# A change to a kernel

A Trainium2 kernel in Tile. Each change is traced through the code before it is run; then its result is given, and at the end why.

## The reference

~~~python
import jax, jax.numpy as jnp
from jax import lax
import numpy as np
D_MODEL = 2048
BATCH = 1
SEQ = 256
DEPTH = 1
DEC_BATCH = 8
DEC_SEQ = 8
PAST_LEN = 2048
PAGE_SIZE = 128
N_HEADS = 4
D_QK = D_MODEL // 2
D_V = D_MODEL
DK_HEAD = D_QK // N_HEADS
DV_HEAD = D_V // N_HEADS
GATE_RANK = 16
GATE_NORMALIZER = 16
CHUNK = 16
D_POOL = D_MODEL // 2
POOL_GROUPS = 4
POOL_WINDOWS = (2, 4, 8, 16)
POOL_BUF = 15
POOL_IN_G = D_POOL // POOL_GROUPS
POOL_OUT_G = D_MODEL // POOL_GROUPS
N_IN = 2 * D_QK + 2 * D_V + D_POOL + 2 * D_MODEL + GATE_RANK
D_FF = ((8 * D_MODEL + 3 * 256 - 1) // (3 * 256)) * 256
EPS = 1e-6
kernel_name = "gla_pool_hybrid_adaln_decode_step"
def _rmsnorm(x, g):
    xf = x.astype(jnp.float32)
    y = xf * lax.rsqrt(jnp.mean(xf * xf, axis=-1, keepdims=True) + EPS)
    return (y * g.astype(jnp.float32)).astype(x.dtype)
def _gla(q, k, v, loga, s0):
    B, L, H, _ = q.shape
    n = -(-L // CHUNK)
    pad = n * CHUNK - L
    def prep(a):
        a = jnp.pad(a.astype(jnp.float32), ((0, 0), (0, pad), (0, 0), (0, 0)))
        return a.reshape(B, n, CHUNK, H, a.shape[-1]).transpose(1, 0, 3, 2, 4)
    q, k, v, loga = prep(q), prep(k), prep(v), prep(loga)
    b = jnp.cumsum(loga, axis=3)
    b_last = b[:, :, :, -1:, :]
    qe = q * jnp.exp(b)
    ke = k * jnp.exp(-b)
    kd = k * jnp.exp(b_last - b)
    decay = jnp.exp(b_last[:, :, :, 0, :])
    mask = jnp.tril(jnp.ones((CHUNK, CHUNK), dtype=bool))
    att = jnp.where(mask, jnp.einsum('nbhcd,nbhsd->nbhcs', qe, ke), 0.0)
    o_intra = jnp.einsum('nbhcs,nbhse->nbhce', att, v)
    def step(s, inp):
        qe_n, kd_n, v_n, dec_n = inp
        o = jnp.einsum('bhcd,bhde->bhce', qe_n, s)
        s = dec_n[..., None] * s + jnp.einsum('bhcd,bhce->bhde', kd_n, v_n)
        return s, o
    s_fin, o_inter = lax.scan(step, s0.astype(jnp.float32), (qe, kd, v, decay))
    o = (o_intra + o_inter).transpose(1, 0, 3, 2, 4).reshape(B, n * CHUNK, H, DV_HEAD)[:, :L]
    return o, s_fin
def _pool(u_ext, pos0, w_pool, pool_scale):
    B, T, _ = u_ext.shape
    L = T - POOL_BUF
    uf = u_ext.astype(jnp.float32).reshape(B, T, POOL_GROUPS, POOL_IN_G)
    cs = jnp.concatenate([jnp.zeros((B, 1, POOL_GROUPS, POOL_IN_G), jnp.float32),
                          jnp.cumsum(uf, axis=1)], axis=1)
    end = cs[:, POOL_BUF + 1:]
    u_new = uf[:, POOL_BUF:]
    pos = pos0 + jnp.arange(L)
    outs = []
    for g, w in enumerate(POOL_WINDOWS):
        start = cs[:, POOL_BUF + 1 - w: POOL_BUF + 1 - w + L, g]
        cnt = jnp.minimum(pos + 1, w).astype(jnp.float32)[None, :, None]
        outs.append((end[:, :, g] - start) / cnt - u_new[:, :, g])
    d = jnp.stack(outs, axis=2).astype(u_ext.dtype)
    y = jnp.einsum('blgi,gio->blgo', d, w_pool).reshape(B, L, D_MODEL)
    return y * pool_scale
def _layer(x, c, s0, buf0, pos0, w_ada, b_ada, norm1_g, w_in, w_a2, b_a, gla_norm_g,
           w_pool, pool_scale, w_o, norm2_g, w_gu, w_down):
    B, L, _ = x.shape
    mod = jax.nn.silu(c) @ w_ada + b_ada
    sh1, sc1, g1, sh2, sc2, g2 = [m[:, None, :] for m in jnp.split(mod, 6, axis=-1)]
    h = _rmsnorm(x, norm1_g) * (1 + sc1) + sh1
    p = h @ w_in
    sizes = [D_QK, D_QK, D_V, D_V, D_POOL, D_MODEL, D_MODEL]
    idx = [int(i) for i in np.cumsum(sizes)]
    q, k, v, og, u, ga, gb, alr = jnp.split(p, idx, axis=-1)
    gk = alr @ w_a2 + b_a
    loga = jax.nn.log_sigmoid(gk.astype(jnp.float32)) / GATE_NORMALIZER
    q = q.reshape(B, L, N_HEADS, DK_HEAD) * (DK_HEAD ** -0.5)
    k = k.reshape(B, L, N_HEADS, DK_HEAD)
    v = v.reshape(B, L, N_HEADS, DV_HEAD)
    o, s_new = _gla(q, k, v, loga.reshape(B, L, N_HEADS, DK_HEAD), s0)
    o = _rmsnorm(o, gla_norm_g).reshape(B, L, D_V).astype(x.dtype)
    y_a = o * jax.nn.silu(og)
    u_ext = jnp.concatenate([buf0.astype(u.dtype), u], axis=1)
    y_b = _pool(u_ext, pos0, w_pool, pool_scale)
    buf_new = u_ext[:, -POOL_BUF:]
    merged = jax.nn.sigmoid(ga) * y_a + jax.nn.sigmoid(gb) * y_b
    x = x + g1 * (merged @ w_o)
    h2 = _rmsnorm(x, norm2_g) * (1 + sc2) + sh2
    gate, up = jnp.split(h2 @ w_gu, 2, axis=-1)
    x = x + g2 * ((jax.nn.silu(gate) * up) @ w_down)
    return x, s_new, buf_new
def setup_inputs(seed: int = 0) -> dict:
    key = jax.random.key(seed)
    ks = jax.random.split(key, 24)
    f32 = jnp.float32
    nrm = lambda k, s, sc: jax.random.normal(k, s, f32) * sc
    return {
        "x_prompt": nrm(ks[0], (BATCH, SEQ, D_MODEL), 1.0),
        "x_sample": nrm(ks[1], (DEC_BATCH, DEC_SEQ, D_MODEL), 1.0),
        "state_gla": nrm(ks[2], (DEPTH, DEC_BATCH, N_HEADS, DK_HEAD, DV_HEAD), 1.0),
        "state_pool": nrm(ks[3], (DEPTH, DEC_BATCH, POOL_BUF, D_POOL), 1.0),
        "c_prompt": nrm(ks[4], (BATCH, D_MODEL), 1.0),
        "c_sample": nrm(ks[5], (DEC_BATCH, D_MODEL), 1.0),
        "w_ada": nrm(ks[6], (DEPTH, D_MODEL, 6 * D_MODEL), 0.5 * D_MODEL ** -0.5),
        "b_ada": nrm(ks[7], (DEPTH, 6 * D_MODEL), 0.02),
        "norm1_g": 1.0 + nrm(ks[8], (DEPTH, D_MODEL), 0.1),
        "w_in": nrm(ks[9], (DEPTH, D_MODEL, N_IN), D_MODEL ** -0.5),
        "w_a2": nrm(ks[10], (DEPTH, GATE_RANK, D_QK), GATE_RANK ** -0.5),
        "b_a": nrm(ks[11], (DEPTH, D_QK), 0.1),
        "gla_norm_g": 1.0 + nrm(ks[12], (DEPTH, DV_HEAD), 0.1),
        "w_pool": nrm(ks[13], (DEPTH, POOL_GROUPS, POOL_IN_G, POOL_OUT_G), POOL_IN_G ** -0.5),
        "pool_scale": 1.0 + nrm(ks[14], (DEPTH, D_MODEL), 0.1),
        "w_o": nrm(ks[15], (DEPTH, D_MODEL, D_MODEL), D_MODEL ** -0.5),
        "norm2_g": 1.0 + nrm(ks[16], (DEPTH, D_MODEL), 0.1),
        "w_gu": nrm(ks[17], (DEPTH, D_MODEL, 2 * D_FF), D_MODEL ** -0.5),
        "w_down": nrm(ks[18], (DEPTH, D_FF, D_MODEL), D_FF ** -0.5),
        "final_norm_g": 1.0 + nrm(ks[19], (D_MODEL,), 0.1),
    }
def reference(x_prompt, x_sample, state_gla, state_pool, c_prompt, c_sample,
              w_ada, b_ada, norm1_g, w_in, w_a2, b_a, gla_norm_g, w_pool, pool_scale,
              w_o, norm2_g, w_gu, w_down, final_norm_g):
    xp, xs = x_prompt, x_sample
    gla_p, pool_p, gla_s, pool_s = [], [], [], []
    for l in range(DEPTH):
        lw = (w_ada[l], b_ada[l], norm1_g[l], w_in[l], w_a2[l], b_a[l], gla_norm_g[l],
              w_pool[l], pool_scale[l], w_o[l], norm2_g[l], w_gu[l], w_down[l])
        s0_p = jnp.zeros((BATCH, N_HEADS, DK_HEAD, DV_HEAD), jnp.float32)
        buf0_p = jnp.zeros((BATCH, POOL_BUF, D_POOL), xp.dtype)
        xp, s_p, b_p = _layer(xp, c_prompt, s0_p, buf0_p, 0, *lw)
        xs, s_s, b_s = _layer(xs, c_sample, state_gla[l], state_pool[l], PAST_LEN, *lw)
        gla_p.append(s_p)
        pool_p.append(b_p)
        gla_s.append(s_s)
        pool_s.append(b_s)
    y_prompt = _rmsnorm(xp, final_norm_g)
    y_sample = _rmsnorm(xs, final_norm_g)
    return (y_prompt, y_sample, jnp.stack(gla_p), jnp.stack(pool_p), jnp.stack(gla_s), jnp.stack(pool_s))
_drawn_inputs = setup_inputs
def setup_inputs(seed=0):
    import zlib
    import numpy as np
    out = dict(_drawn_inputs(seed))
    spreads = {}
    factors = {'gla_norm_g': 5.246, 'pool_scale': 3.734}
    for name, (base, spread) in spreads.items():
        noise = np.random.default_rng([zlib.crc32(name.encode()), seed]).standard_normal(out[name].shape)
        drawn = base * np.exp(spread * noise) if base else spread * noise
        out[name] = __import__('jax').numpy.asarray(drawn.astype(out[name].dtype))
    for name, factor in factors.items():
        out[name] = (out[name] * factor).astype(out[name].dtype)
    return out
~~~

## The kernel

This version passes the check below. Parts that the changes do not touch are left out, as marked.

~~~python
from contextlib import ExitStack, nullcontext
import numpy as np
import concourse.bacc as _bacc
import concourse.bass as bass
import concourse.tile as tile
from concourse import mybir
from concourse.masks import make_identity
from concourse.bass_utils import run_bass_kernel_spmd
F32 = mybir.dt.float32
F32R = mybir.dt.float32r
I32 = mybir.dt.int32
AF = mybir.ActivationFunctionType
# ... lines 13 to 16 left out
P = 128
TP, NB, LS = 256, 8, 8
TS = NB * LS
T = TP + TS
D = 2048
KT = D // P
FF = 5632
FT = FF // P
H, DK, DV = 4, 256, 512
WINDOWS = (2, 4, 8, 16)
PB = 15
# ... lines 28 to 32 left out
WB = 4
AB = 3
SLICES = ((0, 2), (2, 4), (4, 6), (6, 8), (8, 12), (12, 16))
def shape_constants():
# ... lines 37 to 46 left out
    after = (s > c).astype(np.float32)
# ... lines 48 to 69 left out
def body(tc, A):
    nc = tc.nc
    ctx = ExitStack()
    cp = ctx.enter_context(tc.tile_pool(name="cp", bufs=1))
    wp = ctx.enter_context(tc.tile_pool(name="wp", bufs=3))
# ... lines 75 to 81 left out
    def nm(s):
        uid[0] += 1
        return "%s_%d" % (s, uid[0])
    def misc():
        return pmisc.tile([P, 512], F32, tag="m", name=nm("pm"))
    V, S, G, PE = nc.vector, nc.scalar, nc.gpsimd, nc.tensor
# ... lines 88 to 91 left out
        S.activation(out, in_, AF.Ln, scale=scale, bias=epst)
        S.activation(out, out, AF.Exp, scale=-0.5)
    cst = cp.tile([P, 2 * P + 64], F32, name="cst")
    msk = cp.tile([P, 2 * P], I32, name="msk")
    ident = cst[:, 0:P]
    ones = cst[:, P:2 * P]
# ... lines 98 to 101 left out
    epst = cp.tile([P, 1], F32, name="epst")
    V.memset(epst, EPS)
    onet = cp.tile([P, 1], F32, name="onet")
    V.memset(onet, 1.0)
    mod = cp.tile([P, 6 * KT, 9], F32, name="mod")
    scT = cp.tile([P, KT, 32], F32, name="scT")
    bada = cp.tile([P, 6 * KT], F32, name="bada")
    vec = cp.tile([P, 4 * KT + 4], F32, name="vec")
    N1G, N2G, FG, PSC, GNG = vec[:, 0:16], vec[:, 16:32], vec[:, 32:48], vec[:, 48:64], vec[:, 64:68]
    alr = cp.tile([P, 3 * P], F32, name="alr")
# ... lines 112 to 119 stand in the diff
            more.reverse()
            if more[0] is not None:
                pool, bufs = more[0], 2
        t = (pool or wp).tile([P, nk, nn], F32, tag=tag, bufs=bufs, name=nm("raw"))
        last_raw[:] = [nc.sync.dma_start(t, src).ins]
        return t
    def split(raw):
        n = raw.shape[2]
        hi = wp.tile([P, 512 // n, n], F32R, tag="whi", bufs=WB, name=nm("whi"))
        lo = wp.tile([P, 512 // n, n], F32R, tag="wlo", bufs=WB, name=nm("wlo"))
# ... lines 130 to 135 stand in the diff
        step = 512 // nn
        for k in range(0, nk, step):
            hi, lo = split(raw[:, k:min(k + step, nk)])
            for j in range(hi.shape[1]):
                yield k + j, hi[:, j], lo[:, j]
    def mm3(ps, whi, wlo, xhi, xlo, start, stop):
# ... lines 142 to 156 stand in the diff
    def projs(wcols, k0, k1, xh, xl):
        pp = [pmain.tile([P, 2, 512], F32, tag="pm", name=nm("ps")) for _ in wcols]
        for c0 in range(k0, k1, 4):
            nk = min(4, k1 - c0)
            for ps, (w, col) in zip(pp, wcols):
                for j, whi, wlo in split_chunk(w[:, c0:c0 + nk, col:col + 256], nk, 256):
                    kt = c0 + j
                    for i in range(2):
                        mm3(ps[:, i, :T], whi[:, i * P:(i + 1) * P], wlo[:, i * P:(i + 1) * P],
                            xh[kt], xl[kt], kt == k0, kt == k1 - 1)
        return pp
    def proj2(w, col, k0, k1, xh, xl):
        pp = [pmain.tile([P, 2, 512], F32, tag="pm", name=nm("ps")) for _ in range(2)]
        for c0 in range(k0, k1, 2):
            nk = min(2, k1 - c0)
            for j, whi, wlo in split_chunk(w[:, c0:c0 + nk, col:col + 512], nk, 512):
                kt = c0 + j
# ... lines 174 to 181 left out
    wdn = A["w_down"][0].rearrange("(kt p) n -> p kt n", p=P)
# ... lines 183 to 188 left out
    def hada(sec, b0, t, pool):
        blk = sec * KT + b0
        w = 2 * P
        ps = misc()
# ... lines 193 to 199 left out
        pt = misc()
        for i in range(2):
            tr(pt[:, i * P:(i + 1) * P], sb[:, i * P:(i + 1) * P])
        dst = mod[:, blk:blk + 2, :]
# ... lines 204 to 206 left out
        V.tensor_tensor(dst, dst, bb, op=ALU.add)
# ... lines 208 to 211 left out
    BURSTS = [(sec, b, nb, k0, nk) for sec, b, nb, nk in PLAN for k0 in range(0, KT, nk)]
# ... lines 213 to 215 left out
    ada_want = []
    ada_ps = []
    def ada_piece(after=None):
        n, t, r = ada_want.pop(0)
        sec, b, nb, k0, nk = BURSTS[n]
        step = min(nk, 16 // nb)
        col = (sec * KT + b) * P
        with tc.issue_after(after) if after is not None else nullcontext():
            nc.gpsimd.dma_start(t[:, r:r + step], wada[:, k0 + r:k0 + r + step, col:col + nb * P])
    tick = cp.tile([P, 1], F32, name="tick")
    def anchor(src):
        return G.tensor_copy(tick, src).ins
    def ada_load(n, bufs, tag="big"):
        if n < len(BURSTS) and n not in ada_raw:
            sec, b, nb, k0, nk = BURSTS[n]
            t = ada_raw[n] = apool[0].tile([P, nk, nb * P], F32, tag=tag, bufs=bufs, name=nm("araw"))
            ada_want.extend((n, t, r) for r in range(0, nk, min(nk, 16 // nb)))
    def ada_all(after=None):
        while ada_want:
            ada_piece(after)
    def ada_burst():
        n = len(ada_done)
        sec, b, nb, k0, nk = BURSTS[n]
# ... lines 239 to 242 left out
        ps = ada_ps[0]
        first = True
        with tc.high_priority(), tc.issue_after(last_mm[0]):
            for r in range(nk - 4, -1, -4):
# ... lines 247 to 249 left out
                first = False
        if k0 + nk < KT:
            return
        pt = misc()
# ... lines 254 to 262 left out
        if b == KT - nb:
            dst = mod[:, sec * KT:(sec + 1) * KT, :]
# ... lines 265 to 286 left out
    gp = mix.enter_context(tc.tile_pool(name="gp", bufs=1))
    merged = [gp.tile([P, 4, T], F32, name="mg%d" % k) for k in range(H)]
    class G0:
        pass
    def new_group(h):
        g = G0()
        g.h = h
        g.q = gp.tile([P, 2, T], F32, tag="q", name=nm("q"))
# ... lines 295 to 305 stand in the diff
        with tc.high_priority():
            evac_now(ps, g, kind, i, acc)
    def evac_now(ps, g, kind, i, acc):
        src = ps[:, :, 0:T]
        if kind == "u":
            up, us = u_parts(g)
            sp, ssm = ps[:, :, 0:TP], ps[:, :, TP:T].rearrange("p f (b t) -> p f b t", t=LS)
            if acc:
                V.tensor_tensor(up, sp, up, op=ALU.add)
# ... lines 315 to 321 left out
        if acc is not None or kind in "qkv":
            dst = getattr(g, kind)[:, 2 * i:2 * i + 2, :]
        if acc is not None or kind in "qkv":
            sc = 1.0 / 16.0 if kind == "q" else 1.0
            if acc:
                V.scalar_tensor_tensor(dst, src, sc, dst, op0=ALU.mult, op1=ALU.add)
            elif i == 0:
                S.activation(dst, src, AF.Copy, scale=sc)
            else:
                V.tensor_scalar(dst, src, sc, None, op0=ALU.mult)
# ... lines 332 to 341 stand in the diff
            V.tensor_tensor(og, src, sg, op=ALU.mult)
        else:
            G.tensor_tensor(og, og, sg, op=ALU.mult)
    def units(h):
        return [("q", 0, OQ + DK * h), ("k", 0, OK_ + DK * h), ("v", 0, OV + DV * h),
                ("v", 1, OV + DV * h + 256), ("u", 0, OU + 256 * h),
# ... lines 348 to 356 stand in the diff
        st = []
        u = g.u
        def s_sp():
            E["sp"] = gp.tile([NB * PB, 256], F32, tag="sp", name=nm("sp"))
            nc.gpsimd.dma_start(E["sp"], A["state_pool"][0, :, :, 256 * h:256 * h + 256].rearrange("b r c -> (b r) c"))
        st.append(s_sp)
        def s_hist():
            G.memset(u[:, :, 0:PB], 0.0)
            _, us = u_parts(g)
# ... lines 366 to 371 left out
        def s_buf():
            _, us = u_parts(g)
# ... lines 374 to 413 left out
        def s_y():
# ... lines 415 to 419 left out
            for i, ps in enumerate(pp):
                for e in range(2):
                    ee = 2 * i + e
                    V.scalar_tensor_tensor(g.gb[:, ee], ps[:, e, 0:T], PSC[:, 4 * h + ee:4 * h + ee + 1], g.gb[:, ee],
                                           op0=ALU.mult, op1=ALU.mult)
        return st, [s_y]
    with tc.tile_pool(name="head", bufs=1) as xp:
        junk = xp.tile([P, D], F32, name="junk")
        crow = junk[0:9, :]
        nc.sync.dma_start(crow[0:1, :], A["c_prompt"])
        nc.sync.dma_start(crow[1:9, :], A["c_sample"])
        xn = [xp.tile([P, D], F32, name="xn%d" % i) for i in range(3)]
        G.memset(xn[2][TS:P], 0.0)
# ... lines 433 to 438 stand in the diff
        csig = xp.tile([P, KT, 9], F32, name="csig")
        crT = pt[:, 0:256].rearrange("p (k r) -> p k r", r=16)[:, :, 0:9]
        S.activation(csig, crT, AF.Sigmoid)
        V.tensor_tensor(scT[:, :, 0:9], crT, csig, op=ALU.mult)
        vr0 = xp.tile([6 * KT, P], F32, name="vr0")
        nc.sync.dma_start(vr0, A["b_ada"].rearrange("o (r p) -> (o r) p", p=P))
        vr1 = xp.tile([4 * KT + 4, P], F32, name="vr1")
        for j, n in enumerate(("norm1_g", "norm2_g", "final_norm_g", "pool_scale")):
            a = A[n] if n == "final_norm_g" else A[n][0]
# ... lines 448 to 453 left out
        pt = misc()
# ... lines 455 to 463 left out
        S.activation(ssq, ssq, AF.Sqrt, scale=1.0 / D, bias=epst)
# ... lines 465 to 474 left out
        def h_pre(k):
# ... lines 476 to 479 left out
            xh = xhs[k] = xp.tile([P, T], F32, tag="xh", bufs=4, name=nm("xh"))
# ... lines 481 to 483 left out
        def h_post(k):
            xh = xhs.pop(k)
            affine(xh, 1, 0, k)
            hilo(hh[k], hl[k], xh)
        def alr_proj(walr, cum):
            V.tensor_copy(cumr, cum)
            pa = misc()
# ... lines 491 to 496 left out
            G.memset(alr, 0.0)
            G.memset(alr[0:32, :], 1.0)
            for j in range(4):
                V.tensor_copy(alr[32 * j:32 * j + 16, 0:T], pa[32 * j:32 * j + 16, 0:T])
        g0 = new_group(0)
        new_gates(g0)
        def h_rows(b):
            def load(s):
                raws[s, b] = hada_load(s, b, xp, nc.gpsimd)
# ... lines 506 to 513 stand in the diff
            h_rows(0)[4]()
        us = [u for u in units(0) if u[0] in "qku"] + [u for u in units(0) if u[0] not in "qku" and u[1] == 0]
        apool = [xp]
        for si, (k0, k1) in enumerate(SLICES):
            last = k1 == KT
# ... lines 519 to 524 stand in the diff
                    nc.gpsimd.dma_start(cum, A["cf"][:, 64:CFW])
                    nc.gpsimd.dma_start(invc, A["cf"][:, 0:64])
            done = 0
            for ui, (kind, i, col) in enumerate(us):
                want = len(bg) * (ui + 1) // len(us)
                while done < want:
                    bg[done]()
                    done += 1
                if kind in "qku":
# ... lines 534 to 539 left out
                if last and ui == 0:
                    pst, psy = pool_steps(g0)
# ... lines 542 to 552 left out
    lp = mix.enter_context(tc.tile_pool(name="lp", bufs=1))
# ... lines 554 to 556 left out
    kdP = lp.tile([P, 2, NB, 32], F32R, name="kdP")
    vTP = lp.tile([P, 4, NB, 32], F32R, name="vTP")
# ... lines 559 to 564 left out
    def gla_steps(g):
        h = g.h
        st = []
        E = {}
        def s_wa2():
# ... lines 570 to 574 left out
        def s_gk():
            pa, pb = misc(), misc()
# ... lines 577 to 595 left out
            E["dec"] = lp.tile([P, 2, NB], F32, tag="dec", name=nm("dec"))
            E["EX"] = lp.tile([P, 2, 480], F32, tag="EX", name=nm("EX"))
        def s_exp(d):
            def f():
                pa, pb = misc(), misc()
                ds = slice(d * P, (d + 1) * P)
                for ps, s, rhs, a, b in ((pa, 0, M0, 0, NM0), (pa, 2, MS, NM0, NM0 + NMS), (pb, 1, M1, 0, NM1)):
                    PE.matmul(ps[:, a:b], lhsT=E["lgh"][:, s, ds], rhs=rhs, start=True, stop=False)
                    PE.matmul(ps[:, a:b], lhsT=E["lgl"][:, s, ds], rhs=rhs, start=False, stop=True)
                EQ, EK, EX = E["EQ"][:, d], E["EK"][:, d], E["EX"][:, d]
                i16 = 1.0 / 16.0
                for dst, sc in ((EQ, i16), (EK, -i16)):
                    S.activation(dst[:, 0:P], pa[:, 0:P], AF.Exp, scale=sc)
                    S.activation(dst[:, P:2 * P], pb[:, 0:P], AF.Exp, scale=sc)
                    S.activation(dst[:, TP:T], pa[:, NM0:NM0 + TS], AF.Exp, scale=sc)
                S.activation(EX[:, 0:144], pa[:, P:NM0], AF.Exp, scale=i16)
                S.activation(EX[:, 144:416], pb[:, P:NM1], AF.Exp, scale=i16)
                S.activation(EX[:, 416:480], pa[:, NM0 + TS:NM0 + 2 * TS], AF.Exp, scale=i16)
            return f
        def s_prod():
            EQ, EK, EX, q, k = E["EQ"], E["EK"], E["EX"], g.q, g.k
# ... lines 617 to 620 left out
                V.tensor_copy(E["dec"][:, d], s3(EQ[:, d, TP:T])[:, :, LS - 1])
# ... lines 622 to 638 left out
        def s_vstack():
# ... lines 640 to 646 left out
        def s_att():
            pa = misc()
            qj = []
            for n in range(2):
                t = w4([P, 2, 3, 4, 32])
                base = 128 if n == 0 else 400
                for d in range(2):
                    qq = E["EQ"][:, d, n * P:(n + 1) * P].rearrange("p (i t) -> p i t", t=32)
                    e = E["EX"][:, d, base:base + 16].rearrange("p (j i) -> p j i", i=4)[:, 0:3, :]
# ... lines 656 to 670 stand in the diff
            for n in range(2):
                V.copy_predicated(attT[:, 2 * n], msk[:, 0:P], pa[:, 2 * n * P:2 * n * P + P])
            S.copy(attT[:, 1], pb[:, 0:P])
        def s_nat():
            vn = w4([P, 2, DV])
            for s in range(2):
                pt = misc()
                for e in range(4):
                    tr(pt[:, e * P:(e + 1) * P], g.v[:, e, s * P:(s + 1) * P])
                S.copy(vn[:, s], pt)
            E["vn"] = vn
        def s_nat2():
            vp = lp.tile([P, 2, DV], F32R, tag="vp", name=nm("vp"))
# ... lines 684 to 691 stand in the diff
            pt = misc()
            for d in range(2):
                tr(pt[:, d * P:(d + 1) * P], E["kdA"][:, d])
                tr(pt[:, DK + d * P:DK + (d + 1) * P], E["EX"][:, d, 144:272])
            kdn = w4([P, 2, DK])
            V.tensor_copy(kdn, pt.rearrange("p (s d) -> p s d", s=2))
# ... lines 698 to 715 stand in the diff
                pt = misc()
                for e in (2 * e2, 2 * e2 + 1):
                    po = pt[:, (e % 2) * TP:(e % 2) * TP + TP]
                    PE.matmul(po, lhsT=E["vn"][:, 0, e * P:(e + 1) * P],
                              rhs=attT[:, 0:2].rearrange("p a t -> p (a t)"), start=True, stop=False)
                    PE.matmul(po[:, P:TP], lhsT=E["vn"][:, 1, e * P:(e + 1) * P], rhs=attT[:, 2],
                              start=False, stop=True)
                S.copy(E["o"][:, 2 * e2:2 * e2 + 2, 0:TP], pt.rearrange("p (e t) -> p e t", e=2))
# ... lines 724 to 734 left out
        def s_attP():
            for gg in range(2):
                pt = misc()
                for d in range(2):
                    PE.matmul(pt[:, 0:P], lhsT=keP[:, d, 4 * gg:4 * gg + 4, :].rearrange("p b r -> p (b r)"),
                              rhs=qeP[:, d, 4 * gg:4 * gg + 4, :].rearrange("p b r -> p (b r)"),
                              start=d == 0, stop=d == 1)
                V.copy_predicated(attP[:, gg], msk[:, P:2 * P], pt[:, 0:P])
# ... lines 743 to 752 stand in the diff
        def s_inter(gg):
            def f():
                pt = E["oi"] = misc()
                PE.matmul(pt, lhsT=attP[:, gg], rhs=E["vp"][:, gg].bitcast(F32), start=True, stop=False,
                          skip_group_check=True)
                for d in (1, 0):
                    for j in range(4):
                        PE.matmul(pt[32 * j:32 * j + 32, :], lhsT=qeP[:, d, 4 * gg + j, :], rhs=E["S0", gg, d][:, j],
                                  start=False, stop=d == 0, tile_position=(0, 32 * j), skip_group_check=True)
            return f
        def s_oback(gg):
            def f():
                t = lp.tile([P, DV], F32, tag="sf", name=nm("osn"))
                S.copy(t, E["oi"])
                p2 = misc()
                for e in range(4):
                    tr(p2[:, e * P:(e + 1) * P], t[:, e * P:(e + 1) * P])
                src = p2.rearrange("p (e j t) -> p e j t", e=4, t=32)
# ... lines 771 to 787 stand in the diff
            acc = lp.tile([P, T], F32, tag="acc", name=nm("acc"))
            sq = w4([P, 3, T])
            S.activation(acc, o[:, 0], AF.Square)
            S.activation(sq, o[:, 1:4], AF.Square)
            for e in range(3):
                V.tensor_tensor(acc, acc, sq[:, e], op=ALU.add)
            pt = misc()
            PE.matmul(pt[:, 0:T], lhsT=ones, rhs=acc, start=True, stop=True)
            rs = acc
            with tc.high_priority():
                exp_ln_set(S.copy(lp.tile([P, 1], F32, tag="one", name=nm("one")), pt[:, 0:1]).ins)
# ... lines 799 to 811 stand in the diff
        def f():
            for e in range(4):
                o = E["o"][:, e]
                V.tensor_tensor(o, o, g.og[:, e], op=ALU.mult)
                V.tensor_tensor(g.gb[:, e], o, g.gb[:, e], op=ALU.add)
        return f
    queue = []
    def pump(n):
        for _ in range(min(n, len(queue))):
            queue.pop(0)()
    with tc.issue_after(spilt[-1]):
        nc.gpsimd.dma_start(A["o_ps"][0, :, 0:PB - LS, :], A["state_pool"][0, :, LS:PB, :])
    st, E = gla_steps(g0)
    def sig0():
        for kind in ("og", "ga", "gb"):
            for i in range(2):
# ... lines 828 to 855 stand in the diff
    ml = [hp.tile([P, T], F32R, tag="hl%d" % k, name="ml%d" % k) for k in range(KT)]
    for k in range(KT):
        hilo(mh[k], ml[k], merged[k // 4][:, k % 4])
    mix.close()
    acx.close()
    fp = ctx.enter_context(tc.tile_pool(name="fp", bufs=1))
    fa = ctx.enter_context(tc.tile_pool(name="fa", bufs=1))
# ... lines 863 to 869 stand in the diff
        sq = fp.tile([P, T], F32, tag="sq", bufs=2, name=nm("sq"))
        ins = S.activation(sq, x1[k], AF.Square).ins
        V.tensor_tensor(acc, acc, sq, op=ALU.add)
        return ins
    def residual(ps, i, k, sec):
        V.scalar_tensor_tensor(x1[k][:, 0:TP], ps[:, i, 0:TP], modp(sec, k), x1[k][:, 0:TP],
                               op0=ALU.mult, op1=ALU.add)
        t = fp.tile([P, TS], F32, tag="rt", bufs=2, name=nm("rt"))
        V.tensor_tensor(s3(t), s3(ps[:, i, TP:T]), mods(sec, k), op=ALU.mult)
        V.tensor_tensor(x1[k][:, TP:T], x1[k][:, TP:T], t, op=ALU.add)
# ... lines 880 to 885 stand in the diff
                    nc.sync.dma_start(x1[k], xspill[k])
    ada_load(AMIX, 2)
    ada_load(AMIX + 1, 2)
    for ui in range(8):
        ps = proj(wo, 256 * ui, 0, KT, mh, ml, between=x1_rows)
        for i in range(2):
            residual(ps, i, 2 * ui + i, 2)
            k = 2 * ui + i
            sq = sq_acc(acc, k, k == 0)
# ... lines 895 to 901 stand in the diff
        last_mm[:] = [PE.matmul(pt[:, 0:T], lhsT=ones, rhs=acc, start=True, stop=True).ins]
        rs = fp.tile([P, T], F32, tag="rs", name=nm("rs"))
        rsqrt(rs, pt[:, 0:T], 1.0 / D)
        return rs
    more[:] = [fa, None]
    ada_burst()
    rs = rstd_bcast(acc)
# ... lines 909 to 911 left out
    for k in range(KT):
        t = fa.tile([P, T], F32, tag="h2", bufs=3, name=nm("h2"))
        V.scalar_tensor_tensor(t[:, 0:TP], x1[k][:, 0:TP], modp(4, k), rs[:, 0:TP], op0=ALU.mult, op1=ALU.mult)
        eng = V if k < 2 else G
        eng.tensor_tensor(t[:, TP:T], xs[:, k], rs[:, TP:T], op=ALU.mult)
        eng.tensor_tensor(s3(t[:, TP:T]), s3(t[:, TP:T]), mods(3, k), op=ALU.add)
        S.activation(h2h[k][:, 0:TP], t[:, 0:TP], AF.Identity, bias=modp(3, k))
        S.copy(h2h[k][:, TP:T], t[:, TP:T])
        V.scalar_tensor_tensor(h2l[k][:, 0:TP], t[:, 0:TP], modp(3, k), h2h[k][:, 0:TP].bitcast(F32),
                               op0=ALU.add, op1=ALU.subtract)
        V.tensor_sub(h2l[k][:, TP:T], t[:, TP:T], h2h[k][:, TP:T].bitcast(F32))
    wcx.close()
# ... lines 924 to 931 stand in the diff
            sg = fa.tile([P, 2, T], F32, tag="sg", name=nm("sg"))
            if f == 0:
                pg, pu = projs(((wgu, f * P), (wgu, FF + f * P)), 0, KT, h2h, h2l)
                S.activation(sg, pg[:, :, 0:T], AF.Silu)
            else:
                pg = proj(wgu, f * P, 0, KT, h2h, h2l)
                S.activation(sg, pg[:, :, 0:T], AF.Silu)
                pu = proj(wgu, FF + f * P, 0, KT, h2h, h2l)
            V.tensor_tensor(sg, pu[:, :, 0:T], sg, op=ALU.mult)
            th = f2.tile([P, 2, T], F32R, tag="ah%d" % ((f - f0) // 2), name=nm("ah"))
            tl = f2.tile([P, 2, T], F32R, tag="al%d" % ((f - f0) // 2), name=nm("al"))
# ... lines 943 to 945 left out
            if pi == 0 and f >= 2:
                if f in (4, 8, 12, 16):
                    ada_burst()
                if f in (2, 4, 8, 12):
                    ada_load(len(ada_done), 1)
                    ada_all()
        if pi == 0:
            bcx.close()
        else:
            hcx.close()
# ... lines 956 to 1010 stand in the diff
       "final_norm_g")
OUTS = (("y_p", (1, TP, D)), ("y_s", (NB, LS, D)), ("o_gp", (1, 1, H, DK, DV)), ("o_pp", (1, 1, PB, 1024)),
        ("o_gs", (1, NB, H, DK, DV)), ("o_ps", (1, NB, PB, 1024)))
def kernel(**inputs):
    arrays = {n: np.ascontiguousarray(inputs[n]) for n in INS}
    arrays["cf"], arrays["ci"] = shape_constants()
    nc = _bacc.Bacc("TRN2", target_bir_lowering=False, num_devices=1)
    A = {n: nc.dram_tensor(n, a.shape, mybir.dt.from_np(a.dtype), kind="ExternalInput").ap()
         for n, a in arrays.items()}
    for n, s in OUTS:
        A[n] = nc.dram_tensor(n, s, F32, kind="ExternalOutput").ap()
# ... lines 1022 to 1025 left out
~~~

## The check

Each version is built for the chip and then run in the instruction-level simulator with its race detector on. The run must end, and the outputs must be finite and agree with the reference within bounds. A version can fail by a data race, a semaphore race, a deadlock, NaN or inf, wrong values, a read of memory that it has not written, or a refusal by the build. The simulator fills memory that was never written with NaN and refuses most reads of bytes that still belong to an earlier tile. Tile gives a tile its slot at its first write; tiles of one tag take their slots in the order in which the code first writes them, while other ready work may be reordered; a deadlock over slots is found when the kernel is built. The race detector takes semaphore waits and drains, with what follows from them, as order. Queue order serves between TensorE's matmuls and transposes, except in the row-tile case below; on another engine it does not order a compute instruction's write after an earlier compute instruction's read, whatever the distance. It also counts as data races, when nothing orders them, two engines on one PSUM bank and 32-partition quadrant, reads included; two matmuls from different row tiles of one tiling mode into one bank and quadrant; and two Pool instructions in which different Q7 cores both read or both write the same 16 partitions, the cores being counted from each operand's start partition. A wait on an engine's compute instruction covers its earlier compute instructions. Most reads of SBUF or PSUM bytes last written under another tensor's name are refused, padding included.

## Change 1, to the kernel above

~~~diff
--- before.py
+++ after.py
@@ -112,8 +112,12 @@
     def tr(out, in_):
         k = in_.shape[0]
         PE.transpose(out, in_, ident[:k, :k])
+    identr = cp.tile([P, P], F32R, name="identr")
+    def trr(out, in_):
+        PE.transpose(out.bitcast(F32R), in_, identr)
     more = []
     last_raw = []
+    last_hi = []
     last_mm = []
     def raw_chunk(src, nk, nn, pool=None, tag="raw", bufs=3):
         if pool is None and more:
@@ -130,6 +134,7 @@
         hi, lo = hi[:, 0:raw.shape[1]], lo[:, 0:raw.shape[1]]
         S.copy(hi, raw)
         V.tensor_sub(lo, raw, hi.bitcast(F32))
+        last_hi[:] = [hi]
         return hi, lo
     def split_chunk(src, nk, nn):
         raw = raw_chunk(src, nk, nn)
@@ -142,15 +147,17 @@
         PE.matmul(ps, lhsT=whi, rhs=xhi, start=start, stop=False)
         PE.matmul(ps, lhsT=whi, rhs=xlo, start=False, stop=False)
         last_mm[:] = [PE.matmul(ps, lhsT=wlo, rhs=xhi, start=False, stop=stop).ins]
-    def proj(w, col, k0, k1, xh, xl, between=None):
+    def proj(w, col, k0, k1, xh, xl, between=None, halves=False):
         ps = pmain.tile([P, 2, 512], F32, tag="pm", name=nm("ps"))
         for c0 in range(k0, k1, 4):
             nk = min(4, k1 - c0)
-            for j, whi, wlo in split_chunk(w[:, c0:c0 + nk, col:col + 256], nk, 256):
-                kt = c0 + j
-                for i in range(2):
-                    mm3(ps[:, i, :T], whi[:, i * P:(i + 1) * P], wlo[:, i * P:(i + 1) * P],
-                        xh[kt], xl[kt], kt == k0, kt == k1 - 1)
+            parts = [(i, c0 + j, whi, wlo) for j, whi, wlo in split_chunk(w[:, c0:c0 + nk, col:col + 256], nk, 256)
+                     for i in range(2)]
+            if halves and c0 + nk == k1:
+                parts.sort(key=lambda p: p[0])
+            for i, kt, whi, wlo in parts:
+                mm3(ps[:, i, :T], whi[:, i * P:(i + 1) * P], wlo[:, i * P:(i + 1) * P],
+                    xh[kt], xl[kt], kt == k0, kt == k1 - 1)
             if between:
                 between(c0 - k0)
         return ps
@@ -295,11 +302,11 @@
         g.k = gp.tile([P, 2, T], F32, tag="k", name=nm("k"))
         g.v = gp.tile([P, 4, T], F32, tag="v", name=nm("v"))
         g.u = gp.tile([P, 2, UEW], F32, tag="u", name=nm("u"))
+        g.gb = merged[h]
         return g
     def new_gates(g):
         g.og = gp.tile([P, 4, T], F32, tag="og", name=nm("og"))
         g.ga = merged[2] if g.h == 0 else None
-        g.gb = merged[g.h]
     def u_parts(g):
         return g.u[:, :, PB:UEP], g.u[:, :, UEP:UEW].rearrange("p f (b t) -> p f b t", t=PB + LS)
     def evac(ps, g, kind, i, acc):
@@ -332,10 +339,10 @@
             return
         gates(g, kind, i, src)
     def gates(g, kind, i, src):
-        og, gb = g.og[:, 2 * i:2 * i + 2, :], g.gb[:, 2 * i:2 * i + 2, :]
         if kind == "gb":
-            S.activation(gb, src, AF.Sigmoid)
+            S.activation(g.gb[:, 2 * i:2 * i + 2, :], src, AF.Sigmoid)
             return
+        og = g.og[:, 2 * i:2 * i + 2, :]
         sg = gp.tile([P, 2, T], F32, tag="sg", name=nm("sg"))
         S.activation(sg, src, AF.Sigmoid)
         if kind == "og":
@@ -348,9 +355,9 @@
                 ("og", 0, OOG + DV * h), ("og", 1, OOG + DV * h + 256),
                 ("ga", 0, OGA + DV * h), ("ga", 1, OGA + DV * h + 256),
                 ("gb", 0, OGB + DV * h), ("gb", 1, OGB + DV * h + 256)]
+    lps = []
     def w4(shape, dt=F32):
         return lps[0].tile(shape, dt, tag="w4", bufs=4, name=nm("w4"))
-    lps = []
     def pool_steps(g):
         h = g.h
         E = {}
@@ -433,6 +440,7 @@
         x2d = A["x_prompt"][0]
         V.memset(scT, 0.0)
         make_identity(nc, ident)
+        S.copy(identr, ident)
         pt = misc()
         for k in range(KT):
             tr(pt[:, 16 * k:16 * k + 9], crow[:, k * P:(k + 1) * P])
@@ -506,8 +514,6 @@
             return ([lambda: load(0), lambda: (h_pre(b), h_pre(b + 1)), lambda: load(1),
                      lambda: hada(0, b, raws.pop((0, b)), xp),
                      lambda: (hada(1, b, raws.pop((1, b)), xp), h_post(b), h_post(b + 1))])
-        walr = xp.tile([P, KT, 32], F32, name="walr")
-        G.memset(walr, 0.0)
         for f in h_rows(0)[1::2]:
             f()
         with tc.high_priority():
@@ -519,6 +525,8 @@
             bg = [] if last else [f for b in range(*SLICES[si + 1], 2) for f in h_rows(b)]
             if last:
                 with tc.issue_after(spilt[-1]):
+                    walr = xp.tile([P, KT, 32], F32, name="walr")
+                    V.memset(walr, 0.0)
                     nc.gpsimd.dma_start(walr[:, :, 0:16], win[:, :, OAL:OAL + 16])
                     nc.gpsimd.dma_start(msk, A["ci"])
                     cum = xp.tile([P, NM0 + NM1 + NMS], F32, name="cum")
@@ -656,15 +664,18 @@
                     V.tensor_tensor(t[:, d], qq.unsqueeze(1).broadcast_to([P, 3, 4, 32]),
                                     e.unsqueeze(3).broadcast_to([P, 3, 4, 32]), op=ALU.mult)
                 qj.append(t)
-            for n in range(2):
+            first = None
+            for n in (1, 0):
                 ko = 0 if n == 0 else 2 * P
-                for d in range(2):
+                for d in (1, 0):
                     for j in range(4):
                         rhs = (qj[n][:, d, j].rearrange("p i t -> p (i t)") if j < 3
                                else E["EQ"][:, d, n * P:(n + 1) * P])
-                        PE.matmul(pa[32 * j:32 * j + 32, ko:ko + P],
-                                  lhsT=E["EK"][:, d, n * P + 32 * j:n * P + 32 * j + 32], rhs=rhs,
-                                  start=d == 0, stop=d == 1, tile_position=(0, 32 * j))
+                        with tc.high_priority(), tc.issue_after(first) if first else nullcontext():
+                            mm = PE.matmul(pa[32 * j:32 * j + 32, ko:ko + P],
+                                           lhsT=E["EK"][:, d, n * P + 32 * j:n * P + 32 * j + 32], rhs=rhs,
+                                           start=d == 1, stop=d == 0, tile_position=(0, 32 * j))
+                        first = first or mm.ins
             pb = misc()
             for d in range(2):
                 PE.matmul(pb[:, 0:P], lhsT=E["EX"][:, d, 0:P], rhs=E["q2"][:, d], start=d == 0, stop=d == 1)
@@ -684,8 +695,7 @@
             for gg in range(2):
                 pt = misc()
                 for e in range(4):
-                    tr(pt[:, e * P:(e + 1) * P],
-                       vTP[:, e, 4 * gg:4 * gg + 4, :].rearrange("p b r -> p (b r)").bitcast(F32))
+                    trr(pt[:, e * P:(e + 1) * P], vTP[:, e, 4 * gg:4 * gg + 4, :].rearrange("p b r -> p (b r)"))
                 S.copy(vp[:, gg], pt)
             E["vp"] = vp
         def s_nat3():
@@ -698,18 +708,11 @@
             E["kdn"] = kdn
         def s_kpn(gg):
             def f():
-                kpn = E["kpn"] = w4([P, 4, DK], F32R)
-                G.memset(kpn.bitcast(F32), 0.0)
+                kpn = E["kpn"] = w4([P, DK], F32R)
                 pt = misc()
                 for d in range(2):
-                    tr(pt[:, d * P:(d + 1) * P],
-                       kdP[:, d, 4 * gg:4 * gg + 4, :].rearrange("p b r -> p (b r)").bitcast(F32))
-                for j in range(4):
-                    sl = slice(32 * j, 32 * j + 32)
-                    if j % 2:
-                        V.tensor_copy(kpn[sl, j, :], pt[sl, 0:DK])
-                    else:
-                        S.copy(kpn[sl, j, :], pt[sl, 0:DK])
+                    trr(pt[:, d * P:(d + 1) * P], kdP[:, d, 4 * gg:4 * gg + 4, :].rearrange("p b r -> p (b r)"))
+                S.copy(kpn, pt[:, 0:DK])
             return f
         def s_o(e2):
             def f():
@@ -743,10 +746,10 @@
         def s_load(gg):
             def f():
                 for d in range(2):
-                    if gg == 0 and d == 0 and h > 0:
-                        after = anchor(g.v[:, 2, 0:1])
+                    if gg == 0 and d == 0:
+                        after = anchor(g.v[:, 2, 0:1] if h > 0 else E["EX"][:, 1, 0:1])
                     t = E["S0", gg, d] = lp.tile([P, 4, DV], F32, tag="S0", bufs=2, name=nm("S0"))
-                    with tc.issue_after(after) if gg == 0 and h > 0 else nullcontext():
+                    with tc.issue_after(after) if gg == 0 else nullcontext():
                         nc.gpsimd.dma_start(t, A["state_gla"][0, 4 * gg:4 * gg + 4, h, d * P:(d + 1) * P, :]
                                             .rearrange("b p e -> p b e"))
             return f
@@ -771,17 +774,24 @@
                 for e in range(4):
                     V.tensor_copy(s3(E["o"][:, e, TP + 32 * gg:TP + 32 * gg + 32]), src[:, e, :, 0:LS])
             return f
-        def s_state(gg, d, j0):
+        def s_state(gg, d):
             def f():
                 t = E["S0", gg, d]
-                for j in (j0, j0 + 1):
-                    pt = misc()
-                    PE.matmul(pt, lhsT=E["kpn"][:, j, d * P:(d + 1) * P], rhs=E["vp"][:, gg], start=True, stop=True)
+                pts = [misc() for j in range(4)]
+                for j in range(4):
+                    V.memset(pts[j][0:1, 0:1], 0.0)
+                last = None
+                for j in (3, 2, 1, 0):
+                    sl = slice(32 * j, 32 * j + 32)
+                    with tc.high_priority(), tc.issue_after(last) if last else nullcontext():
+                        mm = PE.matmul(pts[j], lhsT=E["kpn"][sl, d * P:(d + 1) * P], rhs=E["vp"][sl, gg], start=True,
+                                       stop=True, tile_position=(32 * j, 0))
+                    last = mm.ins
+                for j in range(4):
                     c = 4 * gg + j
-                    V.scalar_tensor_tensor(t[:, j], t[:, j], E["dec"][:, d, c:c + 1], pt, op0=ALU.mult, op1=ALU.add)
-                if j0 == 2:
-                    nc.gpsimd.dma_start(A["o_gs"][0, 4 * gg:4 * gg + 4, h, d * P:(d + 1) * P, :]
-                                        .rearrange("b p e -> p b e"), t)
+                    V.scalar_tensor_tensor(t[:, j], t[:, j], E["dec"][:, d, c:c + 1], pts[j], op0=ALU.mult, op1=ALU.add)
+                nc.gpsimd.dma_start(A["o_gs"][0, 4 * gg:4 * gg + 4, h, d * P:(d + 1) * P, :]
+                                    .rearrange("b p e -> p b e"), t)
             return f
         def s_norm():
             o = E["o"]
@@ -799,13 +809,13 @@
                 rsqrt(rs, pt[:, 0:T], 1.0 / DV)
             for e in range(4):
                 V.scalar_tensor_tensor(o[:, e], o[:, e], GNG[:, e:e + 1], rs, op0=ALU.mult, op1=ALU.mult)
-        st += [s_load(0), s_load(1), s_wa2, s_gk, s_exp(0), s_exp(1), s_prod, s_vstack, s_nat2, s_nat3, s_attP,
+        st += [s_wa2, s_gk, s_exp(0), s_exp(1), s_load(0), s_load(1), s_prod, s_vstack, s_nat2, s_nat3, s_attP,
                s_kpn(0), s_inter(0), s_oback(0)]
         for d in range(2):
-            st += [s_state(0, d, 0), s_state(0, d, 2)]
+            st += [s_state(0, d)]
         st += [s_att, s_nat, s_o(0), s_o(1), s_sfin(0), s_sfin(1), s_kpn(1), s_inter(1), s_oback(1)]
         for d in range(2):
-            st += [s_state(1, d, 0), s_state(1, d, 2)]
+            st += [s_state(1, d)]
         st += [s_norm]
         return st, E
     def merge_step(g, E):
@@ -828,28 +838,36 @@
                 gates(g0, kind, i, getattr(g0, kind)[:, 2 * i:2 * i + 2, :])
     queue += pst + st[:PSY] + [sig0] + st[PSY:] + psy + [merge_step(g0, E)]
     RATE = 10
-    BURST_UNITS = (None, (1, 3, 9, 10)) + ((0, 1, 2, 3, 6, 8, 9, 10),) * 2
-    LOAD_UNITS = (None, (0, 1, 7, 9, 10)) + ((0, 1, 2, 5, 6, 8, 9, 10),) * 2
+    BURST_UNITS = (None, (1, 3, 9, 10), (0, 2, 3, 4, 5, 7, 9, 10), (1, 2, 3, 4, 6, 7, 9, 10))
+    LOAD_UNITS = (None, (0, 1, 7, 9, 10)) + BURST_UNITS[2:]
     for h in range(1, H):
         pump(RATE)
         g = new_group(h)
-        for ui, (kind, i, col) in enumerate(units(h)):
+        st, E = gla_steps(g)
+        order = units(h) if h == 3 else units(h)[9:] + units(h)[:9]
+        for ui, (kind, i, col) in enumerate(order):
             if kind == "og" and i == 0:
                 pump(len(queue))
                 new_gates(g)
             ps = proj(win, col, 0, KT, hh, hl)
             evac(ps, g, kind, i, None)
+            if kind == "v" and i == 1:
+                pump(len(queue))
+                queue += st
             if kind == "u":
-                pump(len(queue))
-                st, E = gla_steps(g)
                 pst, psy = pool_steps(g)
-                queue += pst + st
+                queue[:0] = pst
             if ui in BURST_UNITS[h]:
                 ada_burst()
             if ui in LOAD_UNITS[h] and len(ada_done) < AMIX:
                 ada_load(len(ada_done), 1)
-                ada_all(None if ui in BURST_UNITS[h] else anchor((g.q if kind == "q" else g.og)[:, 0, 0:1]))
+                done = g.og if kind == "ga" else getattr(g, kind)
+                ada_all(None if ui in BURST_UNITS[h] else anchor(done[:, 2 * i, PB:PB + 1]))
             pump(RATE)
+            if kind == "v" and i == 0:
+                pump(len(queue))
+                queue += [st.pop(0) for _ in range(4)]
+                pump(len(queue))
         queue += psy + [merge_step(g, E)]
     pump(len(queue))
     mh = [hp.tile([P, T], F32R, tag="hh%d" % k, name="mh%d" % k) for k in range(KT)]
@@ -863,7 +881,7 @@
     wcx = ExitStack()
     apool[0] = wcx.enter_context(tc.tile_pool(name="aw", bufs=1))
     x1 = [fp.tile([P, T], F32, name="x1_%d" % k) for k in range(KT)]
-    acc = fp.tile([P, T], F32, tag="acc", name="acc1")
+    acc = fp.tile([P, 3 * P], F32, tag="acc", name="acc1")[:, 0:T]
     def sq_acc(acc, k, first):
         if first:
             return S.activation(acc, x1[k], AF.Square).ins
@@ -880,6 +898,10 @@
     xs = fp.tile([P, KT, TS], F32, name="xs")
     tiny = fp.tile([P, 1], F32, name="tiny")
     def x1_rows(c):
+        if c == 8 and ui > 0 and ada_want:
+            go = fp.tile([P, 1], F32, tag="go", bufs=2, name=nm("go"))
+            V.tensor_copy(go, last_hi[0][:, 0, 0:1].bitcast(F32))
+            ada_piece(anchor(go))
         if c == 0:
             with tc.issue_after(last_raw[0]):
                 for k in (2 * ui, 2 * ui + 1):
@@ -895,7 +917,7 @@
             if k == 12:
                 exp_ln_set(sq)
             gi = G.tensor_tensor(s3(xs[:, k]), s3(x1[k][:, TP:T]), mods(4, k), op=ALU.mult).ins
-            if ada_want:
+            if ada_want and i == 1:
                 ada_piece(gi)
     def rstd_bcast(acc):
         pt = misc()
@@ -924,8 +946,14 @@
     f2 = ctx.enter_context(tc.tile_pool(name="f2", bufs=1))
     bcx = ExitStack()
     apool[0] = bcx.enter_context(tc.tile_pool(name="ax", bufs=1))
-    acc2 = fp.tile([P, T], F32, tag="acc", name="acc2")
+    acc2 = fp.tile([P, 3 * P], F32, tag="acc", name="acc2")
+    G.memset(acc2[:, T:], 0.0)
     parts = ((0, 22), (22, 44))
+    def squares(ps, t, stop):
+        with tc.high_priority():
+            for a in range(3):
+                PE.matmul(ps[:, 2 * a:2 * a + 2], lhsT=t[:, a * P:(a + 1) * P], rhs=ones[:, 0:2], start=False,
+                          stop=stop, skip_group_check=True)
     for pi, (f0, f1) in enumerate(parts):
         ah, al = {}, {}
         for f in range(f0, f1, 2):
@@ -956,55 +984,50 @@
             yp = ctx.enter_context(tc.tile_pool(name="yp", bufs=1, side="right"))
             yn = [yp.tile([P, D], F32, name="yn%d" % i) for i in range(3)]
             xgs = [yp.tile([P, 3 * P], F32, name="xg%d" % i) for i in range(2)]
-            for xg in xgs:
-                G.memset(xg[:, T:3 * P], 0.0)
-            def to_rows(k):
-                xg = xgs[k % 2]
-                S.activation(xg[:, 0:T], x1[k], AF.Copy, scale=FG[:, k:k + 1])
-                pt = misc()
-                for a in range(3):
-                    tr(pt[:, a * P:(a + 1) * P], xg[:, a * P:(a + 1) * P])
-                for a in range(3):
-                    n = P if a < 2 else TS
-                    (S.copy if a == 0 else V.tensor_copy)(yn[a][:n, k * P:(k + 1) * P], pt[:n, a * P:(a + 1) * P])
+            sqs = [yp.tile([P, 3 * P], F32, name="sql%d" % i) for i in range(2)]
+            for t in xgs + sqs:
+                G.memset(t[:, T:3 * P], 0.0)
         for ui in range(8):
-            ps = proj(wdn, 256 * ui, f0, f1, ah, al)
+            ps = proj(wdn, 256 * ui, f0, f1, ah, al, halves=pi == 1 and ui == 7)
             for i in range(2):
                 k = 2 * ui + i
                 residual(ps, i, k, 5)
                 if pi == 1:
-                    sq_acc(acc2, k, k == 0)
                     if ui < 7:
-                        to_rows(k)
+                        sq_acc(acc2[:, 0:T], k, k == 0)
+                    else:
+                        S.activation(sqs[i][:, 0:T], x1[k], AF.Square)
+                        if i == 0:
+                            pss = misc()
+                            PE.matmul(pss[:, 0:6], lhsT=ones, rhs=acc2[:, T:T + 6], start=True, stop=False,
+                                      skip_group_check=True)
+                            squares(pss, acc2, False)
+                        squares(pss, sqs[i], i == 1)
+                    xg = xgs[k % 2]
+                    S.activation(xg[:, 0:T], x1[k], AF.Copy, scale=FG[:, k:k + 1])
+                    pt = misc()
+                    for a in range(3):
+                        tr(pt[:, a * P:(a + 1) * P], xg[:, a * P:(a + 1) * P])
+                    for a in range(3):
+                        n = P if a < 2 else TS
+                        (S.copy if a == 0 else V.tensor_copy)(yn[a][:n, k * P:(k + 1) * P], pt[:n, a * P:(a + 1) * P])
             if pi == 1 and ui == 5:
                 S.activation(tiny, acc2[:, 0:1], AF.Sqrt)
-    pt = misc()
+    rr = fp.tile([P, 6], F32, name="rr")
+    with tc.high_priority():
+        S.activation(rr, pss[:, 0:6], AF.Sqrt, scale=1.0 / D, bias=epst)
+        V.reciprocal(rr, rr)
+    ys = A["y_s"].rearrange("b t d -> (b t) d")
     for a in range(3):
         n = P if a < 2 else TS
-        PE.matmul(pt[:n, 2 * a:2 * a + 2], lhsT=acc2[:, a * P:a * P + n], rhs=ones[:, 0:2], start=True, stop=True)
-    rr = fp.tile([P, 6], F32, name="rr")
-    for a in range(3):
-        n = P if a < 2 else TS
-        S.activation(rr[:n, 2 * a:2 * a + 2], pt[:n, 2 * a:2 * a + 2], AF.Sqrt, scale=1.0 / D, bias=epst[:n])
-        V.reciprocal(rr[:n, 2 * a:2 * a + 2], rr[:n, 2 * a:2 * a + 2])
-    ys = A["y_s"].rearrange("b t d -> (b t) d")
-    def finish(a, c0, c1, eng):
-        n = P if a < 2 else TS
-        sl = yn[a][:n, c0:c1]
-        if eng is V:
-            V.tensor_scalar(sl, sl, rr[:n, 2 * a:2 * a + 1], None, op0=ALU.mult)
-        else:
-            S.activation(sl, sl, AF.Copy, scale=rr[:n, 2 * a:2 * a + 1])
-        dst = A["y_p"][0, a * P:(a + 1) * P] if a < 2 else ys
-        nc.sync.dma_start(dst[:, c0:c1], sl)
-    for a, eng in ((0, V), (1, S), (2, V)):
-        finish(a, 0, 896, eng)
-    for k in (14, 15):
-        to_rows(k)
-    for a, eng in ((0, V), (1, S), (2, V)):
-        finish(a, 896, 1792, eng)
-    for a, eng in ((0, V), (1, S), (2, V)):
-        finish(a, 1792, D, eng)
+        for c in range(2):
+            sl = yn[a][:n, c * 1024:(c + 1) * 1024]
+            if c == 0:
+                V.tensor_scalar(sl, sl, rr[:n, 2 * a:2 * a + 1], None, op0=ALU.mult)
+            else:
+                S.activation(sl, sl, AF.Copy, scale=rr[:n, 2 * a:2 * a + 1])
+            dst = A["y_p"][0, a * P:(a + 1) * P] if a < 2 else ys
+            nc.sync.dma_start(dst[:, c * 1024:(c + 1) * 1024], sl)
     ctx.close()
 INS = ("x_prompt", "x_sample", "state_gla", "state_pool", "c_prompt", "c_sample", "w_ada", "b_ada", "norm1_g",
        "w_in", "w_a2", "b_a", "gla_norm_g", "w_pool", "pool_scale", "w_o", "norm2_g", "w_gu", "w_down",
~~~

### Trace

1. The hunks, in diff order.
   - `identr` (cp, F32R, 512 B) and `trr`; `last_hi`; `split` records `hi`.
   - `proj` collects a chunk into `parts` and can sort its last chunk by half.
   - `g.gb = merged[h]` moves to `new_group`; `gates` reads `g.og` only for kinds other than gb.
   - `lps = []` moves up; `S.copy(identr, ident)`; `walr` moves into the last slice, memset on V.
   - `s_att`: matmul order reversed, with `issue_after(first)`.
   - `s_nat2`, `s_kpn`: F32R transposes; `kpn` becomes [P, 256].
   - `s_load`: an anchor for group 0 too. `s_state`: four misc banks, row tiles at (32j, 0).
   - The `st` order, unit order, burst units and pumping change.
   - `acc` grows to 384 columns; new tag `go`; fewer `ada_piece` calls per unit.
   - Tail: `pss` accumulation, `sqs`, `rr` and the output loops.

2. `identr`. `make_identity(nc, ident)` comes first, then `S.copy(identr, ident)` writes all 128x128, and every `trr` comes later. `PE.transpose(out.bitcast(F32R), in_, identr)` has the input type as output type, as a trn2 transpose needs. `vTP` and `kdP` are F32R tiles, so their values are already rounded and the transpose moves them unchanged. The lines filling them are left out, but the old code read the same full tiles. Legal and initialised as far as printed.

3. `proj`. Does exhausting the generator first need too many weight slots? With nn = 256, `step` is 2, so nk = 4 makes two `whi` and two `wlo` tiles against WB = 4. Nothing waits on itself. For w_down, part 1, k runs 22 to 44: chunks start at 22, 26, 30, 34, 38, 42, the last with nk = 2. Sorting gives (0,42), (0,43), (1,42), (1,43); start was at kt 22 and stop is at 43 for each half. The halves lie in separate 2 KiB banks. Sums are unchanged.

4. `gates` and unit order. For h = 1 and 2 the order is gb0, gb1, q, k, v0, v1, u, og0, og1, ga0, ga1. At gb0 no `g.og` exists yet; `if kind == "gb"` returns before `og` is read. For h = 2, `merged[2]` also served as `g0.ga`. Could that be overwritten early? Group 0's queue is empty by v0 of h = 1 at the latest, where `pump(len(queue))` stands, so its readers are traced well before gb0 of h = 2, and Tile orders the overwrite after them.

5. Pumping. At v0 the first four steps popped are s_wa2, s_gk, s_exp(0), s_exp(1), which need no q, k or v on the printed lines. After v1 the rest enter, starting with s_load(0), whose `anchor(g.v[:, 2, 0:1])` follows the v1 evacuation that writes v[:, 2:4]. For group 0 the anchor reads `E["EX"][:, 1, 0:1]`, written by s_exp(1), now earlier in `st`. `pst` enters ahead of the remainder after u is evacuated. The first ten steps after v1 end at s_oback(0), so `kpn` and `kdn` hold w4 slots while `pst` is traced. Whether pool steps take w4 tiles is left out; two of four slots are visibly taken by then.

6. h = 1 loads at 0, 1, 7, 9, 10 and bursts at 1, 3, 9, 10; afterwards each burst but the last is followed by a load at the same unit, with counts 4, 8, 8 as before. The anchor is used only at units 0 and 7 of h = 1: `merged[1][:, 0, 15:16]` and `g.og[:, 0, 15:16]`, both just evacuated. Each burst finds its load.

7. `s_att`. Both n groups use quadrant j of bank `pa`, and `start` clears the bits of the whole bank in that quadrant. Could the n = 0 start slip between n = 1's start and its d = 0 addition? The first matmul needs qj[1][:, 1], the last V product; V's earlier products cover all the others, and EQ and EK come from earlier steps. Every other matmul is `issue_after(first)`, and as all write one bank of one tile, `pa`, they keep code order: n = 1 d = 1, d = 0, then n = 0. Start is d == 1 and comes first. Column tiles write disjoint quadrants. The reversal does not break this order.

8. `s_state`. Row tiles 3, 2, 1, 0 write four distinct tiles `pts[j]`, each [P, 512] F32, one bank. The Trainium skill says different row tiles may not access one bank together; here no two share one. The operands `kpn[sl]` and `vp[sl, gg]` both start at partition 32j, matching (32j, 0), with M = 128. Only the 32 rows of sequence j contract, the sum the old zero-padded `kpn[:, j]` gave.
   The memset of pts[j][0:1, 0:1] is a 4-byte V write, ordered before the matmul; `start=True` overwrites it. For d = 1, memsets wait until the previous V reads release the banks, so a row-tile change in a reused bank is ordered through V.

9. Do four slots exist? The memsets fix slot order 0..3, while matmul 3 goes first. With three misc slots pts[3] would wait for pts[0], whose matmul is behind matmul 3: a deadlock. `projs` and `proj2` hold two 2-bank pm tiles, so pmain needs four banks and four can remain for `misc`. The pool lines are left out. An open `ada_ps` could hold one more if it comes from misc, also unseen; its next burst does not depend on pts, so that would delay rather than close a cycle. No printed line shows a shortage.

10. `walr`. V.memset fills it, then the DMA writes columns 0:16 of the same tile, ordered by Tile; alr_proj is the reader, and the remaining columns are zero.

11. `x1_rows`. At c = 8, `last_hi[0][:, 0, 0:1]` is a written [P, 1] slice; `go` is written by V and read by Pool. Pieces available: 8 at i == 1 plus 7 at c == 8 = 15. A load has nk·nb/16 pieces; with nk ≤ 16 and one 512-column bank, nb ≤ 4, so two loads have at most 8. All are issued before the burst.

12. Tail. `acc2` takes tag `acc` after `rstd_bcast(acc)`. G zeroes columns 320:384; sq_acc writes 0:320. At ui = 7 the start matmul reads acc2[:, 320:326], zeros, and sets bits on pss[:, 0:6]; the later `start=False` matmuls add pairs of columns, kept behind it by overlap. k = 0..13 come from acc2, 14 and 15 from `sqs`, whose padding is zeroed. `rr` reads six written columns; idle rows give sqrt(EPS), finite. Output loops cover 0:1024 and 1024:2048 for n = 128, 128, 64. `pss` holds one misc slot while transposes rotate through the others. Right sums.

13. Space: cp grows 512 B, fp 256 B and a little, yp 3072 B; totals cannot be formed.

14. Weighing: no fault follows from the printed lines. The riskiest access is the four-bank row-tiled `s_state`, closed by `pts = [misc() for j in range(4)]` giving each row tile its own bank; the residual risk is a deadlock there if fewer than four slots are free. The forecast is a pass.

Verdict before the run: it passes the check (chance of passing: 66 in 100).

### Result

The version passed the check. It also gave the right result on a Trainium2 chip.

## Why change 1 passed

A near version gave wrong values:

~~~text
output 0 (1, 256, 2048): relative error 1.816e+00 (under 2e-2 is asked for); farthest at (0, 136, 1208): -30.126937866210938 for -9.984798431396484
output 1 (8, 8, 2048): relative error 3.735e-06 (under 2e-2 is asked for); farthest at (0, 3, 1947): 0.18002833425998688 for 0.1800856590270996
output 2 (1, 1, 4, 256, 512): relative error 5.403e-06 (under 2e-2 is asked for); farthest at (0, 0, 1, 27, 367): 17.01849937438965 for 17.0186824798584
output 3 (1, 1, 15, 1024): relative error 2.817e-06 (under 2e-2 is asked for); farthest at (0, 0, 7, 554): 3.306584596633911 for 3.3066067695617676
[cut]
~~~

From that version to this one (the hunks that bear on the fault; 8 others are left out):

~~~diff
--- before.py
+++ after.py
@@ -943,8 +950,8 @@
     G.memset(acc2[:, T:], 0.0)
     parts = ((0, 22), (22, 44))
-    def squares(ps, t, start, stop):
+    def squares(ps, t, stop):
         with tc.high_priority():
             for a in range(3):
-                PE.matmul(ps[:, 2 * a:2 * a + 2], lhsT=t[:, a * P:(a + 1) * P], rhs=ones[:, 0:2], start=start,
+                PE.matmul(ps[:, 2 * a:2 * a + 2], lhsT=t[:, a * P:(a + 1) * P], rhs=ones[:, 0:2], start=False,
                           stop=stop, skip_group_check=True)
     for pi, (f0, f1) in enumerate(parts):
@@ -993,6 +1000,8 @@
                         if i == 0:
                             pss = misc()
-                            squares(pss, acc2, True, False)
-                        squares(pss, sqs[i], False, i == 1)
+                            PE.matmul(pss[:, 0:6], lhsT=ones, rhs=acc2[:, T:T + 6], start=True, stop=False,
+                                      skip_group_check=True)
+                            squares(pss, acc2, False)
+                        squares(pss, sqs[i], i == 1)
                     xg = xgs[k % 2]
                     S.activation(xg[:, 0:T], x1[k], AF.Copy, scale=FG[:, k:k + 1])
~~~

The accumulation in `pss` could most easily have broken. All six columns lie in one PSUM bank. The deciding rule comes from the Trainium skill's PSUM page: a matmul that starts a group clears the written bits of the whole 2 KiB bank in each quadrant it touches, and a later `start=False` matmul overwrites where the bit is clear.

This version starts once, with `PE.matmul(pss[:, 0:6], lhsT=ones, rhs=acc2[:, T:T + 6], start=True`. That writes zeros to all six columns and sets their bits. Every later `squares` call uses `start=False`, so it adds.

The near version called `squares(pss, acc2, True, False)`, giving three starts in one bank. The starts for a = 1 and a = 2 cleared the bits of the earlier columns, so `squares(pss, sqs[i], False, i == 1)` overwrote the `acc2` sums for a = 0 and a = 1. Only k = 14 and 15 remained there: about 2/16 of the sum, so outputs about sqrt(8) ≈ 2.8 times too large.

The message fits. Output 0 has relative error 1.816, and its farthest value is about 3.0 times the reference. Output 1 uses a = 2, the last start, and is right at 3.735e-06.

The trace in hindsight. Step 12 decided it: the start matmul "sets bits on pss[:, 0:6]" and the later matmuls add. It did not say that three starts in that bank would lose the first two sums, and step 14 named `s_state` as the riskiest access instead. One detail of step 1 is false, without effect on the verdict: the `ada_piece` calls fall, from at most two to one, only in unit 0, while from unit 1 on `c == 8` and `i == 1` still allow two, which is the 15 that step 11 counts. 

Steps 5, 9, 11 and 13 rested in part on left-out lines: the pool steps' w4 use, the PSUM pool sizes, `PLAN`, and the space totals. The pass settles that the build found room and no slot deadlock, including in the four-tile `s_state`. The chip run was right too, so the right values do not rest on the simulator alone.

To carry over. When several column ranges of one PSUM bank and quadrant accumulate across interleaved matmuls, check that only the first matmul there starts a group, and that the later ones find each column's bit either set over the intended value or clear where an overwrite is meant.
